# A change to a kernel

A Trainium2 kernel in raw Bass. Each change is traced through the code before it is run; then its result is given, and at the end why.

## The inputs

From the reference program:

~~~python
D_MODEL = 1024
BATCH = 1
SEQ = 256
DEPTH = 2
D_MIX = D_MODEL
SB_HEAD_DIM = 64
SB_HEADS = (D_MIX // 2) // SB_HEAD_DIM
SB_WIDTH = SB_HEADS * SB_HEAD_DIM
SB_BLOCK = 128
GLA_HEADS = 4
GLA_DV = (D_MIX // 2) // GLA_HEADS
GLA_DK = GLA_DV // 2
GLA_K_WIDTH = GLA_HEADS * GLA_DK
GLA_V_WIDTH = GLA_HEADS * GLA_DV
GLA_RANK = 16
GLA_GATE_NORM = 16.0
GLA_CHUNK = 64
D_IN_PROJ = 3 * SB_WIDTH + 2 * GLA_K_WIDTH + 2 * GLA_V_WIDTH + GLA_RANK
N_GROUPS = 4
EXPERTS_PER_GROUP = 8
TOP_K_IN_GROUP = 2
D_EXPERT = 256
N_MOD = 6
EPS = 1e-6
MIX_WIDTH = D_MODEL
LRU_WIDTH = MIX_WIDTH // 2
LRU_BLOCKS = 8
LRU_BLOCK_DIM = LRU_WIDTH // LRU_BLOCKS
CONV_WIDTH = 4
LRU_C = 8.0
N_HEADS = 8
HEAD_DIM = (MIX_WIDTH - LRU_WIDTH) // N_HEADS
N_KV = 2
Q_PER_KV = N_HEADS // N_KV
NSA_WIDTH = N_HEADS * HEAD_DIM
KV_WIDTH = N_KV * HEAD_DIM
N_BRANCHES = 3
CMP_BLOCK = 32
CMP_STRIDE = 16
SEL_BLOCK = 64
SEL_TOPN = 16
WINDOW = 512
Q_BLOCK = 128
FORCE_BONUS = 1e4
NEG = -1e30
PEER_HEADS = 8
def setup_inputs(seed=0):
    out = dict(first_inputs(seed))
    for name, value in second_inputs(seed + 1).items():
        if name != "x":
            out[name + "_2"] = value
    return out
def setup_inputs(seed=0):
    import zlib
    import numpy as np
    out = dict(_drawn_inputs(seed))
    spreads = {}
    factors = {'norm_mix': 2.733,
     'b_gk': 2.932,
     'q_gain': 8.0,
     'k_gain': 4.769,
     'gla_gain': 4.872,
     'b_router_grp': 11.707,
     'b_router_exp': 3.533,
     'lru_ba_2': 28.909,
     'lru_bx_2': 8.0,
     'cmp_pos_k_2': 30.392,
     'cmpk_b1_2': 48.414,
     'cmpk_b2_2': 64.0,
     'cmp_pos_v_2': 4.316,
     'cmpv_b1_2': 6.258,
     'cmpv_b2_2': 4.376,
     'gn_lru_g_2': 14.565,
     'gn_nsa_g_2': 15.355}
    for name, (base, spread) in spreads.items():
        noise = np.random.default_rng([zlib.crc32(name.encode()), seed]).standard_normal(out[name].shape)
        drawn = base * np.exp(spread * noise) if base else spread * noise
        out[name] = __import__('jax').numpy.asarray(drawn.astype(out[name].dtype))
    for name, factor in factors.items():
        out[name] = (out[name] * factor).astype(out[name].dtype)
    return out
~~~

## The kernel

This version passes the check below. Parts that the changes do not touch are left out, as marked.

~~~python
import itertools
import math
from contextlib import ExitStack
import numpy as np
import concourse.bass as bass
from concourse import mybir
F32 = mybir.dt.float32
U32 = mybir.dt.uint32
F32R = mybir.dt.float32r
ACT = mybir.ActivationFunctionType
ALU = mybir.AluOpType
AX = mybir.AxisListType
P = 128
D = 1024
KT = D // P
# ... lines 16 to 18 left out
NMOD = 6
# ... lines 20 to 37 left out
RING = 4
RING_AT = 32768
ARENA = RING_AT + 13824
TMW = 2 * NKV * HD + NH * 3
W1_IN, W1_OUT = 24, 8
LN_BANK = (6, 0)
W1_ORDER = [*range(16), *range(20, 24), *range(16, 20), *range(24, 32)]
ADA_FIRST, ADA_REST = 2 * KT, (NMOD - 2) * KT
ADA_RING, ADA_AT, ADA_HEAD = 6, 29440, 10
MOE_PAIRS = 3 * (NE - EPG)
MOE_RAW = 6
BIG_TILES = 2
TILES = BIG_TILES + NG - 1
SLOTS_N = TILES * P
W2_IN, W2_OUT, W2_Q = 20, 8, 16
P_ORDER = [0, 1, 4, 5, 8, 9, 6, 7, 2, 3]
W2_ORDER = [*(2 * j + q for j in P_ORDER for q in range(2)), *range(W2_IN, W2_IN + W2_OUT)]
OUT_BANK = (4, 5, 0, 1)
EARLY, EARLY_1, LATE = 36, 16, 4
GDEEP = 6
PEER_SLOTS = 2 * PK - EARLY
PEER_STEP = 4
def moe_units():
    units, turn = [], 0
    for j in range(EPG):
        for tile in range(BIG_TILES):
            units.append((turn, 0, j, tile))
        turn += 1
        if j < EPG // 2:
            for s in range(4 * j, 4 * j + 4):
                units.append((turn, 1 + s // EPG, s % EPG, BIG_TILES + s // EPG))
                turn += 1
        else:
            units.append((turn, NG - 1, 2 * (j - EPG // 2), TILES - 1))
            turn += 1
    return units
MU = moe_units()
NU = len(MU)
MU_LAST = {turn: u for u, (turn, _, _, _) in enumerate(MU)}
# ... lines 77 to 82 stand in the diff
        order += [(turn + 2, p) for turn, last in MU_LAST.items() for p in range(2) if u == last and turn + 2 in MU_OF]
        order += [(turn + 2, 2) for turn, last in MU_LAST.items() if u == last + 3 and turn + 2 in MU_OF]
    return order
RT_PE = {"logits": 1, "tokens": 2, "ranks": 3, "tokens_1": 4, "gather": 5, "shares": 11, "selT": 12, "out": 13}
RT_N = 16
GA_N = 6
RT_DVE = {"group": 1, "order": 2, "select": 4, "top": 5, "shares": 6, "cw": 7}
def load_order(order):
    order = list(order)
    for turn in SHARED:
        rest = [pair for pair in order if pair not in ((turn, 0), (turn, 1))]
        at = max(rest.index((turn - 2, 2)) + 1, order.index((turn, 1)) - 1)
        order = rest[:at] + [(turn, 0), (turn, 1)] + rest[at:]
    return order
LOAD_ORDER = load_order(split_order())
MOE_ORDER = [pair for pair in split_order() if pair[0] not in SHARED]
assert MOE_ORDER == [pair for pair in LOAD_ORDER if pair[0] not in SHARED]
MOE_AT = {pair: n for n, pair in enumerate(MOE_ORDER)}
assert len(MOE_ORDER) == MOE_PAIRS
def _layout(items):
    at, out = 0, {}
    for name, n in items:
        out[name] = (at, n)
        at += n
    return out, at
CST, CST_N = _layout([
    ("ident", P), ("ones", P), ("headblk", P), ("sufneg", P), ("negones", P), ("glamask", P), ("iota", P), ("anyc", TT),
])
TAB, TAB_N = _layout([("sbmask", 384), ("alibi0", NH * P), ("alibi1", NH * T), ("alibic", TT * NH * NCP)])
C1, C1_N = _layout([
    ("norm_mix", 8), ("norm_ffn", 8), ("b_ada", 48), ("b_gk", 2), ("q_gain", 1), ("k_gain", 1), ("gla_gain", 1),
])
C2, C2_N = _layout([
    ("b_in", W2_IN), ("conv_w", 16), ("conv_b", LT), ("lru_ba", LT), ("lru_bx", LT), ("lam", LT), ("gn_lru", LT),
    ("gn_nsa", LT), ("ln1_g", 8), ("ln1_b", 8), ("ln2_g", 8), ("ln2_b", 8), ("b1k", 1), ("b1v", 1), ("b2k", 1),
    ("pos_k", CB // 2), ("pos_v", CB // 2),
])
CMPW = 16 * HD
X2, X2_N = _layout([("w1k", CMPW), ("w1v", CMPW), ("w2k", 2 * HD), ("w2v", HD), ("wa", LT * P), ("wx", LT * P)])
SEMS = """x_load cst_load col_load row_load slot_done ada_used ada_acc ada_ps csilu pair_evac x_ready x_part norm_sq
# ... lines 123 to 130 left out
def program(nc, a, out, plan=None, dumps=None):
    plan = plan or [("mix", 0), ("moe", 0), ("mix", 1), ("moe", 1), ("nsa", 0), ("peer", 0), ("nsa", 1), ("peer", 1)]
    ctx = ExitStack()
    with ctx:
        def sb(name, shape, dt=F32):
            return ctx.enter_context(nc.sbuf_tensor(name, shape, dt))
        S = {n: ctx.enter_context(nc.semaphore(n)) for n in SEMS}
# ... lines 138 to 161 left out
        mods = sb("mods", [P, DEPTH, NMOD * KT])
# ... lines 163 to 167 left out
        def c1(l, name, j=0, n=None):
            o, m = C1[name]
            return col1[:, l, o + j:o + (m if n is None else j + n)]
        def c2(l, name, j=0, n=None):
            o, m = C2[name]
            return col2[:, l, o + j:o + (m if n is None else j + n)]
# ... lines 174 to 187 left out
        ADA = area([("ring", (3, D)), ("acc", (NMOD, D))], RING_AT + 4 * SLOT)
        ADA_SLOT = [ADA["ring"][:, n] for n in range(3)] + [arena[:, ADA_AT + D * n:ADA_AT + D * n + D] for n in range(3)]
        M = area([
            ("qk", (8, T)), ("qkn", (8, T)), ("gqk", (4, T)), ("gr", (4, T)), ("sbv", (TT, 512)), ("gv", (TT, 512)),
            ("sq", (8, T)), ("rsq", (8, T)), ("z0", (4 * 384,)), ("e0", (4 * 384,)), ("z1", (4 * 384,)), ("e1", (4 * 384,)),
            ("wglr", (KT, RANK)), ("gk2", (2 * P,)), ("glr", (T,)), ("rs", (T,)), ("mixT", (KT, T)),
# ... lines 194 to 261 left out
        def slot_base():
            at, got = 0, {}
            for k, l in plan:
                got[k, l] = at
                at += {"mix": W1_IN + W1_OUT, "moe": 0, "nsa": W2_IN + W2_OUT, "peer": W2_Q + EARLY + PEER_SLOTS}[k]
            return got, at
        BASE, _ = slot_base()
# ... lines 269 to 280 left out
        SIDX = {s: i for i, s in enumerate(plan)}
        TABS = {s: i for i, s in enumerate([s for s in plan if s[0] in ("mix", "nsa")])}
        SPLIT, at = {}, 0
        for k, l in plan:
            SPLIT[k, l] = at
            at += {"peer": PEER_SLOTS}.get(k, 0)
# ... lines 287 to 317 left out
        def _(sp):
# ... lines 319 to 381 left out
            for q, (kind, l) in enumerate(plan):
# ... lines 383 to 385 left out
                if kind == "mix":
                    if l == 0:
                        sp.wait_ge(S["ada_used"], ADA_HEAD)
                    for j in range(W1_IN + W1_OUT):
# ... lines 390 to 408 left out
        def _(pool):
# ... lines 410 to 468 left out
        def _(act):
            A = nc.scalar.activation
            def root(s, rs, bank, eps):
                act.wait_ge(S["norm_ss"], SIDX[s] + 1)
                A(rs, PS[:, bank, 0:T], ACT.Ln, scale=1.0 / D, bias=eps)
# ... lines 474 to 496 left out
            def mix(l):
                s, n0, p0 = ("mix", l), BASE["mix", l], PAIR["mix", l]
# ... lines 499 to 503 left out
                def evac(j):
                    act.wait_ge(S["slot_done"], n0 + 2 * j + 2)
                    A(dst[j], PS[:, (p0 + j) % 4, :].rearrange("p (a b) -> p a b", b=T), ACT.Copy).then_inc(S["pair_evac"], 1)
# ... lines 507 to 566 left out
                for g in range(2):
                    act.wait_ge(S["pv_mm"], 2 * l + g + 1)
                    A(M["mixT"][:, 2 * g:2 * g + 2], PS[:, 5 + g, :].rearrange("p (a b) -> p a b", b=T), ACT.Copy).then_inc(S["outa_ev"], 1)
            def moe(l):
# ... lines 571 to 581 left out
                def gathered(n):
                    act.wait_ge(S["rt_pe"], RT_N * l + RT_PE["gather"] + n)
                    at, src, plain = gathered_part(n)
                    if plain is not None:
# ... lines 586 to 655 left out
            def nsa(l):
                n0, p0, s = BASE["nsa", l], PAIR["nsa", l], SIDX["nsa", l]
# ... lines 658 to 669 left out
                def exps(u):
                    nh, nk, _ = unit_heads(u)
# ... lines 672 to 684 left out
                def rms(q, bank):
                    act.wait_ge(S["g_ss"], 2 * l + q + 1)
                    A(N["rs"][:, T * q:T * q + T], PS[:, bank, 0:T], ACT.Ln, scale=1.0 / 512, bias=LN_EPS)
# ... lines 688 to 748 left out
            def peer(l):
                n0, p0 = BASE["peer", l], PAIR["peer", l]
                for j in range(PH + 1):
                    if j < PH:
                        act.wait_ge(S["slot_done"], n0 + 2 * j + 2)
                        A(Q["pq"][:, 2 * j:2 * j + 2], bank_pair((p0 + j) % 4), ACT.Copy).then_inc(S["pair_evac"], 1)
# ... lines 755 to 802 left out
                n0 += EARLY
                def step(i, first):
                    for j in range(PEER_STEP):
                        for c in range(2):
                            split_hi(("peer", l), EARLY + 2 * j + c, i, 2)
                        act.wait_ge(S["slot_done"], n0 + 1 if first and j == 0 else n0 + 2 * (PEER_STEP * i + j))
                        act.wait_ge(S["pw_ok"], PK * l + EARLY + PEER_STEP * i + j - 1)
                        A(pb[:, j % 2], PS[:, 4 + j, 0:T], ACT.Copy).then_inc(S["up_lo"], 1)
                        act.wait_ge(S["up_sum"], (PK - EARLY) * l + PEER_STEP * i + j + 1)
                        A(pb[:, j % 2], pb[:, j % 2], ACT.Gelu_apprx_tanh).then_inc(S["gelu_ok"], 1)
                step(0, True)
                with act.Fori(1, (PK - EARLY) // PEER_STEP) as i:
                    step(i, False)
                act.wait_ge(S["slot_done"], BASE_SPLIT["peer", l] + PEER_SLOTS)
                for q in range(2):
                    for t in range(TT):
                        last = A(L_["y"][:, t, 512 * q:512 * q + 512], PS[:, 2 * t + q, :], ACT.Copy)
                    last.then_inc(S["y2_ev"], 1)
                layer_norm(l, 1)
            act.wait_ge(S["col_load"], 48)
            A(csil[:], ccol[:], ACT.Silu).then_inc(S["csilu"], 1)
            fns = {"mix": mix, "moe": moe, "nsa": nsa, "peer": peer}
            for kind, l in plan:
                fns[kind](l)
        @block.vector
        def _(dve):
            V = nc.vector
            def ada(l, n0, n1):
                for n in range(l * (ADA_FIRST + ADA_REST) + n0, l * (ADA_FIRST + ADA_REST) + n1):
                    _, k, m = ada_step(n)
                    dve.wait_ge(ada_ready[n % ADA_RING], 16 * (n // ADA_RING + 1))
                    if k == 0:
                        V.tensor_scalar(ADA["acc"][:, m], ADA_SLOT[n % ADA_RING], csil[:, k:k + 1], None, ALU.mult).then_inc(S["ada_used"], 1)
                    else:
                        if m <= 2 or n == l * (ADA_FIRST + ADA_REST) + n0:
                            dve.drain()
                        V.scalar_tensor_tensor(ADA["acc"][:, m], ADA_SLOT[n % ADA_RING], csil[:, k:k + 1], ADA["acc"][:, m],
                                               ALU.mult, ALU.add).then_inc(S["ada_used"], 1)
                    if n - l * (ADA_FIRST + ADA_REST) + 1 in (KT, ADA_FIRST, ADA_FIRST + ADA_REST):
# ... lines 842 to 848 stand in the diff
                    if m0 <= 3 * q + 1 < m1:
                        V.scalar_tensor_tensor(ga[:, q], mod[:, 24 * q + 8:24 * q + 16], 1.0, c1(l, name), ALU.add, ALU.mult)
                dve.drain()
            def norm(s, rs):
                dve.wait_ge(S["norm_rs"], SIDX[s] + 1)
                for k in range(KT):
                    last = V.tensor_tensor(h[:, k], x[:, k], rs, ALU.mult)
                    if SIDX[s]:
                        last.then_inc(S["scaled"], 1)
            def split_lo(s, n, i=0, per=0):
                m = BASE_SPLIT[s] + n
                dve.wait_ge(S["hi_done"], SPLIT[s] + n + 1 + RING * per * i)
                V.tensor_tensor(w_lo[:, m % RING], ring[:, m % RING], w_hi[:, m % RING].bitcast(F32), ALU.subtract)\
                    .then_inc(S["lo_done"], 1)
            def mix(l):
                s, n0, p0 = ("mix", l), BASE["mix", l], PAIR["mix", l]
                if l == 0:
                    dve.wait_ge(S["csilu"], 1)
                    ada(0, 0, KT)
                    norm(s, M["rs"])
                    ada(0, KT, ADA_FIRST)
                    ada_mod(0, 0, 2, 6)
                    dve.drain().then_inc(S["scaled"], KT)
                else:
                    norm(s, M["rs"])
                rest = iter(range(ADA_FIRST, ADA_FIRST + ADA_REST))
                def ada_part(n):
                    got = list(itertools.islice(rest, n))
                    ada(l, got[0], got[-1] + 1)
                ada_part(4)
                dve.wait_ge(S["gl_ln"], l + 1)
                b0, b1 = G["b0"], G["b1"]
                V.scalar_tensor_tensor(b1.rearrange("p (q c) t -> p q (c t)", q=2), G["gy"], 0.0,
                                       b0.rearrange("p (q c) t -> p q (c t)", q=2), ALU.min, ALU.subtract)
                dve.drain()
                V.tensor_scalar(b0, b1, 1.0 / 16.0, None, ALU.mult)
                d, src, dst = 1, b0, b1
                while d < CHUNK:
                    dve.drain()
# ... lines 888 to 890 left out
                assert src is b0
# ... lines 892 to 900 left out
                dve.wait_ge(S["pair_evac"], p0 + 6)
# ... lines 902 to 916 left out
                    dve.wait_ge(S["ln_ok"], 2 * l + g + 1)
                    V.scalar_tensor_tensor(M[f"e{g}"], M[f"z{g}"], 0.0, M[f"e{g}"], ALU.max, ALU.add).then_inc(S["lf_ok"], 1)
                def argument(g):
                    b = 4 - 4 * g
                    dve.wait_ge(S["suf_mm"], 2 * l + g + 1)
                    V.tensor_tensor(M[f"z{g}"], PS[:, b:b + 3, :].rearrange("p a b -> p (a b)"), M[f"z{g}"], ALU.add).then_inc(S["arg_ok"], 1)
                dve.wait_ge(S["tab_load"], 16 * (TABS["mix", l] + 1))
                masked(0)
                ada_part(3)
                log_fail(0)
                masked(1)
                ada_part(2)
                argument(0)
                log_fail(1)
                ada_part(2)
                dve.wait_ge(S["sc_mm"], l + 1)
                V.tensor_tensor(G["sc"], PS[:, 4:6, :].rearrange("p a (b c) -> p (a b) c", c=P),
                                cc("glamask").unsqueeze(1).to_broadcast([P, 8, P]), ALU.mult).then_inc(S["sc_ok"], 1)
                argument(1)
                dve.wait_ge(S["kv_mm"], l + 1)
                st = G["st"]
                for c in range(NCH - 1):
                    for hh in range(GH):
                        o, q = GDK * (hh % 2), hh // 2
                        b, c0 = 6 - 2 * (c % 2), T * (c // 2)
                        kv = PS[o:o + GDK, b, c0 + P * q:c0 + P * q + P]
                        if c == 0:
                            last = V.tensor_copy(st[o:o + GDK, 0, hh], kv)
                        else:
                            last = V.scalar_tensor_tensor(st[o:o + GDK, c, hh], st[o:o + GDK, c - 1, hh],
                                                          G["eb"][o:o + GDK, 4 * q + c, CHUNK - 1:CHUNK], kv, ALU.mult, ALU.add)
                    if c < NCH - 2:
                        dve.drain()
                last.then_inc(S["states"], 1)
                ada_part(4)
                dve.wait_ge(S["o_rs"], l + 1)
                dve.wait_ge(S["grs"], l + 1)
                o2 = M["qk"][:, 0:4]
# ... lines 955 to 962 stand in the diff
                        last = V.scalar_tensor_tensor(x[:, k], PS[:, (p0 + 8 + j) % 4, T * q:T * q + T],
                                                      mods[:, l, 16 + k:17 + k], x[:, k], ALU.mult, ALU.add)
                    last.then_inc(S["pair_evac"], 1)
                    if l == 0:
                        ada(1, 5 * j, min(5 * j + 5, ADA_FIRST))
                dve.drain().then_inc(S["x_ready"], 1)
            def moe(l):
                norm(("moe", l), E["rs"])
                lg, sc = E["lg"], E["sc"]
                V.memset(lg[:, :, NG:8], NEG)
                V.memset(E["cnt"], -1.0)
                dve.wait_ge(S["rt_pe"], RT_N * l + RT_PE["logits"])
                rt = PS[:, 6, 0:TT * 64].rearrange("p (a b) -> p a b", b=64)
                V.tensor_copy(lg[:, :, 0:NG], rt[:, :, 0:NG])
                V.tensor_copy(lg[:, :, 8:8 + NE], rt[:, :, NG:NG + NE])
                dve.drain()
                for t in range(TT):
                    V.max(E["gm8"][:, t], lg[:, t, 0:8])
                dve.drain()
                for t in range(TT):
                    V.max_index(gi[:, t], E["gm8"][:, t], lg[:, t, 0:8])
                V.tensor_scalar(sc[:, :, 0:1], E["gm8"][:, :, 0:1], -1.0, None, ALU.mult)
                dve.drain()
                V.tensor_copy(E["gf"], gi[:])
                dve.drain()
                io = lambda n: cc("iota")[:, 0:n].unsqueeze(1).to_broadcast([P, TT, n])
                V.tensor_tensor(E["oh"], io(NG), E["gf"][:, :, 0:1].to_broadcast([P, TT, NG]), ALU.is_equal).then_inc(S["rt_dve"], 1)
                def token_rest(t):
                    dve.wait_ge(S["tok_hi"], TT * l + t + 1)
                    V.tensor_tensor(tok_lo[:, t], PS[:, 2 * t:2 * t + 2, :].rearrange("p a b -> p (a b)"), tok_hi[:, t].bitcast(F32),
                                    ALU.subtract).then_inc(S["tok_lo"], 1)
                token_rest(0)
                dve.wait_ge(S["rt_pe"], RT_N * l + RT_PE["ranks"])
                iota, bf, base = cc("iota"), E["bf"], E["base"]
                V.scalar_tensor_tensor(E["cnt"][:, 0:NG], iota[:, 0:NG], -0.125, PS[:, 6, 264:264 + NG], ALU.mult, ALU.add)
                dve.drain()
                V.max(E["cmax"], E["cnt"])
                dve.drain()
                V.max_index(bi[:], E["cmax"], E["cnt"])
                dve.drain()
                V.tensor_copy(bf, bi[:])
                dve.drain()
                V.tensor_scalar(first[:], bf[:, 0:NG], float(EPG), None, ALU.mult).then_inc(S["rt_dve"], 1)
                for i in range(1, NG):
                    V.tensor_scalar(base[:, i - 1], iota[:, 0:NG], bf[:, i:i + 1], float(P * (BIG_TILES + i - 1)), ALU.is_equal, ALU.mult)
                dve.drain()
                V.tensor_tensor(base[:, 0], base[:, 0], base[:, 1], ALU.add)
                dve.drain()
                V.tensor_tensor(base[:, 2], base[:, 2], base[:, 0], ALU.add)
                dve.drain()
                V.tensor_tensor(E["pr"], PS[:, 6, 256:264].rearrange("p (a b) -> p a b", b=NG),
                                base[:, 2].unsqueeze(1).to_broadcast([P, TT, NG]), ALU.add)
                dve.drain()
                V.tensor_tensor(E["pr"], E["pr"], E["oh"], ALU.mult)
                dve.drain()
                V.tensor_reduce(E["pos"], E["pr"], AX.X, ALU.add)
                dve.drain()
                for t in range(TT):
                    V.scalar_tensor_tensor(E["posm"][:, t], iota[:, 0:TILES], -float(P), E["pos"][:, t].to_broadcast([P, TILES]),
                                           ALU.mult, ALU.add)
                dve.drain()
                dve.wait_ge(S["rt_pe"], RT_N * l + RT_PE["tokens_1"])
                for t in range(TT):
                    V.tensor_tensor(sel[:, t, 0:TILES - 1], iota.unsqueeze(1).to_broadcast([P, TILES - 1, P]),
                                    E["posm"][:, t, 0:TILES - 1].unsqueeze(2).to_broadcast([P, TILES - 1, P]), ALU.is_equal)
                    V.tensor_tensor(sel[:, t, TILES - 1].rearrange("p (a b) -> p a b", b=P // 2),
                                    iota[:, 0:P // 2].unsqueeze(1).to_broadcast([P, 2, P // 2]),
                                    E["posm"][:, t, TILES - 1:TILES].unsqueeze(2).to_broadcast([P, 2, P // 2]), ALU.is_equal)\
# ... lines 1031 to 1037 stand in the diff
                                    lg[:, t, 8:8 + NE].rearrange("p (g e) -> p g e", g=NG), ohb, ALU.mult)
                dve.drain()
                for t in range(TT):
                    V.tensor_reduce(E["sel"][:, t], E["tmp"][:, t].rearrange("p (g e) -> p e g", g=NG), AX.X, ALU.add)
                dve.drain()
                for t in range(TT):
                    V.max(E["m8"][:, t], E["sel"][:, t])
                dve.drain()
                for t in range(TT):
                    V.max_index(ii[:, t], E["m8"][:, t], E["sel"][:, t])
                V.tensor_tensor(sc[:, :, 3:4], E["m8"][:, :, 1:2], E["m8"][:, :, 0:1], ALU.subtract)
                dve.drain()
                V.tensor_copy(E["if"], ii[:]).then_inc(S["rt_dve"], 1)
                def gathered(n):
                    dve.wait_ge(S["ga_hi"], GA_N * l + n + 1)
                    at, src, _ = gathered_part(n)
                    V.tensor_tensor(hg_lo[:, at[0], at[1]], src, hg_hi[:, at[0], at[1]].bitcast(F32), ALU.subtract).then_inc(S["ga_lo"], 1)
                def weights_lo(turn, p):
                    n = MOE_AT[turn, p]
                    for q in range(2):
                        m = 2 * n + q
                        dve.wait_ge(S["mo_hi"], 2 * MOE_PAIRS * l + m + 1)
                        hi, lo = (dn_hi[:, turn % 2, q], dn_lo[:, turn % 2, q]) if p == 2 else \
                            (gu_hi[:, turn % 2, 2 * p + q], gu_lo[:, turn % 2, 2 * p + q])
                        V.tensor_tensor(lo, raw[:, m % MOE_RAW], hi.bitcast(F32), ALU.subtract).then_inc(S["mo_lo"], 1)
                gathered(0)
                gathered(1)
                weights_lo(0, 0)
                weights_lo(0, 1)
                gathered(2)
                gathered(3)
                gathered(4)
                dve.wait_ge(S["rt_exp"], l + 1)
                V.tensor_scalar(sc[:, :, 4:5], sc[:, :, 2:3], 1.0, None, ALU.add)
                dve.drain()
                V.tensor_tensor(sc[:, :, 4:5], sc[:, :, 4:5], sc[:, :, 1:2], ALU.mult)
                dve.drain()
                V.reciprocal(sc[:, :, 5:6], sc[:, :, 4:5])
                dve.drain()
# ... lines 1077 to 1142 left out
            def nsa(l):
                n0, p0 = BASE["nsa", l], PAIR["nsa", l]
# ... lines 1145 to 1166 left out
                for j in range(2):
                    dve.wait_ge(S["pair_evac"], p0 + j + 1)
# ... lines 1169 to 1199 left out
                def highest(u):
                    br, t, par = UNITS[u]
                    nh, nk, _ = unit_heads(u)
# ... lines 1203 to 1211 left out
                def shares(u):
                    br, t, par = UNITS[u]
                    nh, nk, _ = unit_heads(u)
# ... lines 1215 to 1221 left out
                def windows(q, name):
                    dve.wait_ge(S["pair_evac"], p0 + 7 + q)
# ... lines 1224 to 1278 left out
                dve.wait_ge(S["pair_evac"], p0 + 10)
# ... lines 1280 to 1296 left out
            def peer(l):
                n0 = BASE_SPLIT["peer", l]
                v, iu, wk = Q["v"], Q["iu"], Q["wk"]
                def top16(rows):
                    for val, _, src, _ in rows:
# ... lines 1302 to 1307 left out
                    for val, _, _, work in rows:
                        V.max(val[:, 8:16], work)
                    dve.drain()
                    for val, idx, _, work in rows:
# ... lines 1312 to 1391 left out
                        b = PEER_STEP * i + (EARLY + j)
                        for c in range(2):
                            split_lo(("peer", l), EARLY + 2 * j + c, i, 2)
                        f = pb[:, j % 2]
                        dve.wait_ge(S["up_lo"], (PK - EARLY) * l + PEER_STEP * i + j + 1)
                        V.tensor_tensor(f, f, PS[:, 4 + j, T:2 * T], ALU.add).then_inc(S["up_sum"], 1)
                        dve.wait_ge(S["gelu_ok"], PK * l + b + 1)
                        dve.wait_ge(S["slot_done"], n0 + j - 1 if first and j < 2 else n0 + 2 * (PEER_STEP * i + j) - 1)
                        g = GT[:, b] if isinstance(b, int) else GT[:, bass.ds(b, 1)].rearrange("p b t -> p (b t)")
                        V.tensor_tensor(f, f, g, ALU.mult)
                        dve.drain()
                        share(f, j)
                step(0, True)
                with dve.Fori(1, (PK - EARLY) // PEER_STEP) as i:
                    step(i, False)
                dve.wait_ge(S["slot_done"], BASE_SPLIT["peer", l] + PEER_SLOTS - 1)
                V.tensor_tensor(x[:], x_hi.bitcast(F32), x_lo.bitcast(F32), ALU.add)
                dve.drain()
                for j in range(4):
                    dve.wait_ge(S["y2t"], 4 * l + j + 1)
                    V.scalar_tensor_tensor(x[:, 2 * j:2 * j + 2], x[:, 2 * j:2 * j + 2], ALPHA,
                                           PS[:, 4 + j, :].rearrange("p (b c) -> p b c", c=T), ALU.mult, ALU.add).then_inc(S["z2_ok"], 1)
                dve.drain()
                layer_norm(l, 1)
            fns = {"mix": mix, "moe": moe, "nsa": nsa, "peer": peer}
            dve.wait_ge(S["cst_load"], 16)
            for kind, l in plan:
                fns[kind](l)
        @block.tensor
        def _(pe):
            mm = nc.tensor.matmul
            def mm3(dst, w, m, start, stop):
                mm(dst, w[0], m[0], start=start, stop=False)
                mm(dst, w[0], m[1], start=False, stop=False)
                return mm(dst, w[1], m[0], start=False, stop=stop)
            def filler(n, bank):
                for _ in range(n):
                    mm(PS[:, bank, 0:P], ident, ones, start=True, stop=True)
            def wait_split(s, m, i=0, per=0):
# ... lines 1431 to 1448 stand in the diff
                    for q in range(2):
                        s = n0 + 2 * j + q
                        wait_slot(pe, s)
                        for k in range(KT):
                            if ready and j + q == 0:
# ... lines 1454 to 1460 stand in the diff
                    s = n0 + i
                    wait_slot(pe, s)
                    for q in range(2):
                        for t in range(TT):
                            last = mm(PS[:, 3 + 4 * t, :], h[:, 2 * i + q, P * t:P * t + P], ring[:, s % RING, 512 * q:512 * q + 512],
                                      start=i + q == 0, stop=i == 3 and q == 1)
                    last.then_inc(S["slot_done"], 1)
            def mix(l):
                s, n0, p0 = ("mix", l), BASE["mix", l], PAIR["mix", l]
                for j in range(4):
                    squares(s, M["sq"], j)
                if l == 0:
                    ada_cols(0, 0, 1, 6)
                    ada_cols(0, 1, 2, 6)
                pe.wait_ge(S["aux1_load"], 32 * (l + 1))
                for k in range(KT):
                    pe.wait_ge(S["chunk_ok"], KT * SIDX[s] + k + 1)
                    last = mm(PS[0:RANK, 4, 0:T], M["wglr"][:, k], h[:, k], start=k == 0, stop=k == KT - 1)
                last.then_inc(S["glr_mm"], 1)
                q_, k_, v_ = M["qkn"][:, 0:4], M["qkn"][:, 4:8], M["sbv"]
                def scores(g):
                    b = 4 - 4 * g
                    def near(par):
                        for i in (par, par + 2):
                            o, t = SBD * par, 2 * g + i // 2
                            last = mm(PS[:, b + par, T * (i // 2):T * (i // 2) + T], k_[o:o + SBD, t, 0:P], q_[o:o + SBD, t, :], start=True, stop=True)
                        return last
                    def far(par):
                        for i in (par, par + 2):
                            o, t = SBD * par, 2 * g + i // 2
                            last = mm(PS[:, b + 2, P * (2 * par + i // 2):P * (2 * par + i // 2) + P], k_[o:o + SBD, t, P:T], q_[o:o + SBD, t, P:T],
                                      start=True, stop=True)
                        return last
                    far(0).then_inc(S["z_mm"], 1)
                    near(1)
                    near(0)
                    pe.wait_ge(S["z_mm"], 2 * (2 * l + g) + 1)
                    far(1).then_inc(S["z_mm"], 1)
# ... lines 1499 to 1516 left out
                for j in pairs(n0, p0, 8, h):
# ... lines 1518 to 1536 left out
                pe.wait_ge(S["pair_evac"], p0 + 7)
                scores(1)
                suffix(0)
                pe.wait_ge(S["pair_evac"], p0 + 8)
# ... lines 1541 to 1543 left out
                for hh in range(GH):
                    o, q = GDK * (hh % 2), hh // 2
                    for t in range(TT):
                        r = 4 * (hh % 2) + hh // 2 * 2 + t
                        last = mm(PS[:, 4 + r // 4, P * (r % 4):P * (r % 4) + P], G["ki"][o:o + GDK, q, P * t:P * t + P],
                                  G["qd"][o:o + GDK, q, P * t:P * t + P], start=True, stop=True)
                last.then_inc(S["sc_mm"], 1)
                suffix(1)
                pe.wait_ge(S["gv_ev"], l + 1)
                pe.wait_ge(S["sc_ok"], l + 1)
                for c in range(NCH - 1):
                    r0, t = CHUNK * (c % 2), c // 2
                    b, c0 = 6 - 2 * (c % 2), T * (c // 2)
                    for hh in range(GH):
                        o, q = GDK * (hh % 2), hh // 2
                        last = mm(PS[o:o + GDK, b, c0 + P * q:c0 + P * q + P],
                                  G["kend"][r0:r0 + CHUNK, 2 * t + q, o:o + GDK], M["gv"][r0:r0 + CHUNK, t, GDV * hh:GDV * hh + GDV],
                                  start=True, stop=True)
                last.then_inc(S["kv_mm"], 1)
                token_major(n0 + 20, 0, 2)
                pe.wait_ge(S["states"], l + 1)
                pe.wait_ge(S["arg_ok"], 2 * l + 2)
                for hh in range(GH):
                    o, q = GDK * (hh % 2), hh // 2
                    for t in range(TT):
                        r = 2 * hh + t
                        b, c0 = r // 4, P * (r % 4)
                        chunks = [c for c in (2 * t, 2 * t + 1) if c]
                        rs = 4 * (hh % 2) + hh // 2 * 2 + t
                        mm(PS[:, b, c0:c0 + P], M["gv"][:, t, GDV * hh:GDV * hh + GDV], G["sc"][:, rs], start=True, stop=False)
                        for c in chunks:
                            last = mm(PS[:, b, c0 + CHUNK * (c % 2):c0 + CHUNK * (c % 2) + CHUNK], G["st"][:, c - 1, hh],
                                      G["qd"][:, q, CHUNK * c:CHUNK * c + CHUNK], start=False, stop=c == chunks[-1])
                last.then_inc(S["o_mm"], 1)
                token_major(n0 + 20, 2, 4)
                pe.wait_ge(S["o_sq"], l + 1)
                for b in range(2):
                    last = mm(PS[:, 1 + b, :], ones, M["rsq"][:, 2 * b:2 * b + 2], start=True, stop=True)
                last.then_inc(S["o_ss"], 1)
# ... lines 1583 to 1596 stand in the diff
                for k in range(KT):
                    dst = PS[:, k // 2, T * (k % 2):T * (k % 2) + T]
                    for tile in range(BIG_TILES):
                        for part in (yb_hi, yb_lo):
                            mm(dst, part[:, tile, P * k:P * k + P], selT[:, tile],
                               start=k % 2 == 0 and tile == 0 and part is yb_hi, stop=False, skip_group_check=True)
                    for i in range(NG - 2):
                        pe.wait_ge(S["ys_ev"], 2 * l + i + 1)
                        mm(dst, ysm[:, i, P * k:P * k + P], selT[:, BIG_TILES + i].bitcast(F32), start=False, stop=False, skip_group_check=True)
            def moe(l):
# ... lines 1607 to 1613 stand in the diff
                    return nc.tensor.transpose(PS[:, 2 * t + k // 4, P * (k % 4):P * (k % 4) + P], h[:, k, P * t:P * t + P], ident)
                for k in range(KT):
                    pe.wait_ge(S["chunk_ok"], KT * SIDX[s] + k + 1)
                    for t in range(TT):
                        last = mm(PS[:, 6, 64 * t:64 * t + NG + NE], h[:, k, P * t:P * t + P], E["wr"][:, k], start=False, stop=k == KT - 1,
                                  skip_group_check=True)
                    if k < KT - 1:
                        turn_token(0, k)
                last.then_inc(S["rt_pe"], 1)
                turn_token(0, KT - 1).then_inc(S["rt_pe"], 1)
                pe.wait_ge(S["rt_dve"], 7 * l + RT_DVE["group"])
                oh = E["oh"]
                both = oh.rearrange("p a b -> p (a b)")
                mm(PS[:, 6, 256:256 + 2 * NG], ones, both, start=True, stop=False, skip_group_check=True)
                mm(PS[:, 6, 256:256 + 2 * NG], cc("sufneg"), both, start=False, stop=False, skip_group_check=True)
                for c0 in (256 + NG, 256 + 2 * NG):
                    mm(PS[:, 6, c0:c0 + NG], ones, oh[:, 0], start=False, stop=False, skip_group_check=True)
                mm(PS[:, 6, 256 + 2 * NG:256 + 3 * NG], ones, oh[:, 1], start=False, stop=True, skip_group_check=True).then_inc(S["rt_pe"], 1)
                for k in range(KT):
# ... lines 1633 to 1640 stand in the diff
                    for p, part in enumerate((tok_hi, tok_lo)):
                        for t in range(TT):
                            if n == 0:
                                pe.wait_ge(S["rt_dve"], 7 * l + RT_DVE["select"] - 1 + t)
                                pe.wait_ge(S["tok_lo" if p else "tok_hi"], TT * l + t + 1)
                            for i, k in enumerate(range(ks.start, ks.stop)):
                                if n < 2:
                                    dst = PS[:, k // 2, T * (k % 2):T * (k % 2) + T]
                                else:
                                    dst = PS[:, (4, 0, 2, 4)[n - 2] + i, 0:SLOTS_N - T]
                                first_ = p == 0 and t == 0 and (n >= 2 or k % 2 == 0)
                                last = mm(dst, part[:, t, P * k:P * k + P], sel[:, t, tiles], start=first_, stop=p == 1 and t == TT - 1,
                                          skip_group_check=True)
                    last.then_inc(S["rt_pe"], 1)
                gather(0)
                gather(1)
                pe.wait_ge(S["rt_dve"], 7 * l + RT_DVE["top"])
                gather(2)
                pe.wait_ge(S["ga_lo"], GA_N * l + 1)
                gather(3)
                pe.wait_ge(S["ga_lo"], GA_N * l + 2)
                gather(4)
                filler(12, 7)
                u0 = NU * l
                def hidden_ready(u):
                    if MU[u][0] in SHARED:
                        pe.wait_ge(S["hht_hi"], u0 + u + 1)
                    else:
                        pe.wait_ge(S["hht_lo"], (NU - len(SHARED)) * l + len([v for v in MU[:u + 1] if v[0] not in SHARED]))
                for u in range(NU + 2):
                    if u < NU:
                        turn, place, e, tile = MU[u]
                        b, c0 = turn % 2, P * tile
                        if u == 0:
                            pe.wait_ge(S["ga_lo"], GA_N * l + 2)
                        elif turn in SHARED:
                            pe.wait_ge(S["pair_gu"], 16 * 8 * (len(SHARED) * l + SHARED[turn] + 1))
                        else:
                            pe.wait_ge(S["mo_lo"], 2 * (MOE_PAIRS * l + MOE_AT[turn, 1] + 1))
# ... lines 1680 to 1692 left out
                        for p0, p1 in () if turn in SHARED else ((0, 1), (1, 2)) if u == 0 else ((0, 2),):
                            if u == 0:
                                pe.wait_ge(S["mo_lo"], 2 * (MOE_PAIRS * l + MOE_AT[turn, p0] + 1))
                            for k in range(KT):
                                w = (gu_hi[:, b, 2 * p0:2 * p1, P * k:P * k + P], gu_lo[:, b, 2 * p0:2 * p1, P * k:P * k + P])
                                last = mm3(dst[:, 2 * p0:2 * p1], (hg_hi[:, k, c0:c0 + P], hg_lo[:, k, c0:c0 + P]), w, k == 0, k == KT - 1)
# ... lines 1699 to 1764 left out
            def nsa(l):
                n0, p0, s = BASE["nsa", l], PAIR["nsa", l], SIDX["nsa", l]
# ... lines 1767 to 1816 left out
                def scores(u):
                    br, t, par = UNITS[u]
                    nh, nk, _ = unit_heads(u)
                    b = unit_bank(u)
                    pe.wait_ge(S["pair_evac"], p0 + 5 + br)
# ... lines 1822 to 1852 left out
                def sums(q, bank):
                    pe.wait_ge(S["g_sq"], 2 * l + q + 1)
                    for t in range(LT):
                        last = mm(PS[:, bank, 0:T], ones, N["sq"][:, 4 * q + t], start=t == 0, stop=t == LT - 1)
# ... lines 1857 to 1865 left out
                for i in range(W2_IN):
                    j, q = i // 2, i % 2
                    if q == 0 and p0 + j >= 2:
                        pe.wait_ge(S["pair_evac"], p0 + j - 1)
# ... lines 1870 to 1908 left out
                pe.wait_ge(S["pair_evac"], p0 + 10)
# ... lines 1910 to 1929 left out
                filler(9, 2)
            def peer(l):
                n0, p0, s = BASE["peer", l], PAIR["peer", l], SIDX["peer", l]
                def scores(hd):
                    pe.wait_ge(S["pair_evac"], p0 + hd + 1)
# ... lines 1935 to 1941 left out
                for j in pairs(n0, p0, W2_Q // 2, x, ("peer", l)):
# ... lines 1943 to 2027 left out
                if l + 1 < DEPTH:
                    filler(9, 2)
# ... lines 2030 to 2044 left out
    before = np.where(i < j, 0.0, NEG)
# ... lines 2046 to 2066 left out
def _tiles(w):
    L, _, n = w.shape
    return w.reshape(L, KT, P, n // P, P).transpose(0, 3, 2, 1, 4).reshape(L, n // P, P, SLOT)
def _rows(w):
    L = w.shape[0]
# ... lines 2072 to 2074 left out
def kernel(**inputs):
# ... lines 2076 to 2078 left out
    L = DEPTH
# ... lines 2080 to 2149 left out
~~~

## The check

Each version is built for the chip and then run in the instruction-level simulator with its race detector on. The run must end, and the outputs must be finite and agree with the reference within bounds. A version can fail by a data race, a semaphore race, a deadlock, NaN or inf, wrong values, a read of memory that it has not written, or a refusal by the build. The simulator fills memory that was never written with NaN and refuses most reads of bytes that still belong to an earlier tile. The race detector takes semaphore waits and drains, with what follows from them, as order. Queue order serves between TensorE's matmuls and transposes, except in the row-tile case below; on another engine it does not order a compute instruction's write after an earlier compute instruction's read, whatever the distance. It also counts as data races, when nothing orders them, two engines on one PSUM bank and 32-partition quadrant, reads included; two matmuls from different row tiles of one tiling mode into one bank and quadrant; and two Pool instructions in which different Q7 cores both read or both write the same 16 partitions, the cores being counted from each operand's start partition. A wait on an engine's compute instruction covers its earlier compute instructions. Most reads of SBUF or PSUM bytes last written under another tensor's name are refused, padding included.

## Change 1, to the kernel above

~~~diff
--- before.py
+++ after.py
@@ -77,6 +77,7 @@
 MU_OF = {turn: (place, e) for turn, place, e, _ in MU}
 SHARED = {turn: n for n, turn in enumerate(turn for turn, (place, _) in MU_OF.items() if place == NG - 1)}
 SPLIT_EXPERTS = len(MU_OF) - len(SHARED)
+ADA_CALLS = [(0, 1), (0, 2), (0, 3), (0, NMOD), (1, 1), (1, 2), (1, 3), (1, NMOD)]
 def split_order():
     order = [(0, 0), (0, 1), (0, 2), (1, 0), (1, 1), (1, 2)]
     for u in range(NU + 3):
@@ -842,7 +843,7 @@
                         dve.drain().then_inc(S["ada_acc"], 1)
             def ada_mod(l, m0, m1, bank):
                 mod, ga = mods[:, l], gas[:, l]
-                dve.wait_ge(S["ada_ps"], 3 * l + min(m1, 3))
+                dve.wait_ge(S["ada_ps"], ADA_CALLS.index((l, m1)) + 1)
                 V.tensor_tensor(mod[:, KT * m0:KT * m1], PS[:, bank, KT * m0:KT * m1], c1(l, "b_ada", KT * m0, KT * (m1 - m0)), ALU.add)
                 dve.drain()
                 for q, name in ((0, "norm_mix"), (1, "norm_ffn")):
@@ -955,8 +956,10 @@
                 V.scalar_tensor_tensor(o2, o2, c1(l, "gla_gain"), M["rsq"][:, 4:8], ALU.mult, ALU.mult)
                 dve.drain()
                 V.tensor_tensor(M["mixT"][:, 4:8], o2, M["gr"], ALU.mult).then_inc(S["mixb_ok"], 1)
-                ada_mod(l, 2, NMOD, 7)
+                ada_mod(l, 2, 3, 4)
                 for j in range(4):
+                    if j == 2:
+                        ada_mod(l, 3, NMOD, 5)
                     dve.wait_ge(S["slot_done"], n0 + W1_IN + 2 * j + 2)
                     for q in range(2):
                         k = 2 * j + q
@@ -1031,7 +1034,7 @@
                         .then_inc(S["rt_dve"], 1)
                 token_rest(1)
                 if l == 0:
-                    ada_mod(1, 0, 2, 5)
+                    ada_mod(1, 0, 2, 4)
                 for t in range(TT):
                     ohb = E["oh"][:, t].unsqueeze(2).to_broadcast([P, NG, EPG])
                     V.tensor_tensor(E["tmp"][:, t].rearrange("p (g e) -> p g e", g=NG),
@@ -1431,18 +1434,23 @@
                 pe.wait_ge(S["lo_done"], SPLIT[s] + m - BASE_SPLIT[s] + 1 + RING * per * i)
             def parts(m, c0, c1):
                 return w_hi[:, m % RING, c0:c1], w_lo[:, m % RING, c0:c1]
-            def ada_cols(l, m0, m1, bank):
+            def ada_steps(l, m0, m1, bank):
                 pe.wait_ge(S["ada_acc"], 3 * l + min(m1, 3))
                 for j in range(KT * m0, KT * m1):
                     last = mm(PS[:, bank, j:j + 1], ADA["acc"][:, j // KT, P * (j % KT):P * (j % KT) + P], ones[:, 0:1], start=True, stop=True)
-                last.then_inc(S["ada_ps"], 1)
+                    if j == KT * m1 - 1:
+                        last.then_inc(S["ada_ps"], 1)
+                    yield j
+            def ada_cols(l, m0, m1, bank):
+                for _ in ada_steps(l, m0, m1, bank):
+                    pass
             def squares(s, sq, j, bank=7):
                 pe.wait_ge(S["norm_sq"], 4 * SIDX[s] + j + 1)
                 for k in (2 * j, 2 * j + 1):
                     last = mm(PS[:, bank, 0:T], ones, sq[:, k], start=k == 0, stop=k == KT - 1)
                 if j == 3:
                     last.then_inc(S["norm_ss"], 1)
-            def pairs(n0, p0, n, rhs, ready=None):
+            def pairs(n0, p0, n, rhs, ready=None, between=None):
                 for j in range(n):
                     if p0 + j >= 4:
                         pe.wait_ge(S["pair_evac"], p0 + j - 3)
@@ -1454,7 +1462,12 @@
                                 wait_x(pe, ready, k)
                             last = mm(PS[:, (p0 + j) % 4, T * q:T * q + T], ring[:, s % RING, P * k:P * k + P], rhs[:, k],
                                       start=k == 0, stop=k == KT - 1)
+                            if between and k < KT - 1:
+                                next(between.get(2 * j + q, iter(())), None)
                         last.then_inc(S["slot_done"], 1)
+                        if between and between.get(2 * j + q) is not between.get(2 * j + q + 1):
+                            for _ in between.get(2 * j + q, ()):
+                                pass
                     yield j
             def token_major(n0, i0, i1):
                 for i in range(i0, i1):
@@ -1583,14 +1596,15 @@
                 pe.wait_ge(S["sbv_ev"], l + 1)
                 heads(0)
                 heads(1)
-                ada_cols(l, 2, NMOD, 7)
                 pe.wait_ge(S["outa_ev"], 2 * (l + 1))
                 pe.wait_ge(S["mixb_ok"], l + 1)
-                for j in pairs(n0 + W1_IN, p0 + 8, 4, M["mixT"]):
+                rest = ada_steps(l, 3, NMOD, 5)
+                between = {0: ada_steps(l, 2, 3, 4), 1: rest, 2: rest, 3: rest}
+                if l == 0:
+                    between[7] = ada_steps(1, 0, 1, 4)
+                for j in pairs(n0 + W1_IN, p0 + 8, 4, M["mixT"], between=between):
                     if j:
                         squares(("moe", l), E["sq"], j - 1)
-                if l == 0:
-                    ada_cols(1, 0, 1, 5)
                 squares(("moe", l), E["sq"], 3)
             def scatter_first(l):
                 pe.wait_ge(S["yb_lo"], (BIG_TILES + 1) * l + BIG_TILES)
@@ -1607,7 +1621,7 @@
                 s = ("moe", l)
                 pe.wait_ge(S["rt_load"], 16 * (l + 1))
                 pe.wait_ge(S["row_load"], 16)
-                filler(12, 4)
+                filler(12, 5)
                 for t in range(TT):
                     mm(PS[:, 6, 64 * t:64 * t + NG + NE], ones[0:1, :], row[:, l, 0:NG + NE], start=t == 0, stop=False, skip_group_check=True)
                 def turn_token(t, k):
@@ -1633,8 +1647,8 @@
                     last = turn_token(1, k)
                 last.then_inc(S["rt_pe"], 1)
                 if l == 0:
-                    ada_cols(1, 1, 2, 5)
-                filler(6, 4)
+                    ada_cols(1, 1, 2, 4)
+                filler(6, 5)
                 def gather(n):
                     ks, cols = gathered_part(n)[0]
                     tiles = slice(0, BIG_TILES) if n < 2 else slice(BIG_TILES, TILES)
~~~

### Trace

1. Hunks in order.
 - `ADA_CALLS` is a new list of eight (layer, end-module) pairs.
 - `ada_mod` waits on `ada_ps` by index in that list.
 - DVE `mix`: `ada_mod(l, 2, NMOD, 7)` splits into (2,3) on bank 4 before the loop and (3,6) on bank 5 at `j == 2`.
 - DVE `moe`: the layer 1 call reads bank 4 instead of 5.
 - PE: `ada_cols` becomes the generator `ada_steps`, with a wrapper that drains it.
 - `pairs` gains `between`, consumed between matmuls.
 - PE `mix`: the ada matmuls move into the output projection, on banks 4 and 5, with (1,0,1) in output slot 7.
 - PE `moe`: fillers go to bank 5, and `ada_cols(1, 1, 2, 4)` to bank 4.

2. Does the `ada_ps` numbering match the PE order? Increments run: (0,0,1) gives 1, (0,1,2) gives 2, (0,2,3) in slot 0 gives 3, (0,3,6) in slots 1 to 3 gives 4, (1,0,1) in slot 7 gives 5, (1,1,2) in `moe` gives 6, (1,2,3) gives 7, (1,3,6) gives 8. DVE waits: `ada_mod(0,0,2,6)` index of (0,2) plus 1 = 2; (0,2,3) gives 3; (0,3,6) gives 4; (1,0,2) gives 6; then 7 and 8. All agree, and only PE increments.

3. Generator trips. Slot 0: `if between and k < KT - 1` calls `next` seven times, yielding j=16..22. At slot end, `between.get(0) is not between.get(1)`, so the drain runs j=23 with its increment. `rest` has 24 items (24..47): 7 each in slots 1, 2 and 3 makes 21; slots 1 and 2 see the same object next and skip the drain; slot 3 against `None` drains the last 3 and increments at j=47. Slots 4 to 6 use an empty iterator; the slot 6 drain takes `between.get(6, ())`, which is empty. Slot 7 runs 7 and drains the eighth. In layer 1, slot 7 has no entry. No item is lost or repeated.

4. Is `last` in `pairs` disturbed? The generator has its own local `last`, so `slot_done` stays on the k=7 projection matmul, before the drained ada matmuls. Accumulation groups: projection uses banks (p0+8+j)%4, thus 0..3, and ada uses 4 and 5. By the Trainium skill's PSUM page a start flag clears written bits only in the bank it writes, so an interleaved `start=True` cannot break the open group. Earlier ada columns in bank 4 or 5 keep their data, since only bits are cleared.

5. Are the sums ready? `ada_steps` waits `3 * l + min(m1, 3)`: 3 for both layer 0 calls, 4 for (1,0,1), 5 for (1,1,2). The third increment comes when the 32 rest steps end. Printed `ada_part` calls sum to 15; the other parts stand in left-out lines. No `ada_part` call appears after `mixb_ok`, and the passing code then waited straight for the columns, so all 32 lie before it.

6. Deadlock between DVE and PE in the projection? DVE j=0 needs `ada_ps` 3 (end of slot 0) and slots 0 and 1. PE slots 0 and 1 wait on the ring, not on DVE's j=0; their `pair_evac` bound is p0+5+j, at most p0+8. After pair 1 PE waits in `squares(..., 0)` for `norm_sq`, which follows DVE's j=0 update. DVE j=1 needs slot 3, then runs `ada(1, 5, 10)`, passing step 8 and raising `ada_acc` to 4. DVE j=2 first needs `ada_ps` 4, raised at the end of slot 3, before PE reaches `squares(..., 0)`. PE slot 7 needs `ada_acc` 4, from j=1. No cycle among these. The ada loads feeding steps 48 to 57 are issued in left-out lines; DVE consumes these on its j=0 and j=1 trips, before it needs slots 6 or 7. Nothing printed makes those loads wait for slot 7.

7. Bank 5 ownership in `mix`. ACT reads `PS[:, 5 + g, :]` for `mixT`; PE waits `outa_ev` 2*(l+1) before the pairs, so writes in slots 1 to 3 follow. DVE reads bank 5 at j=2 after `ada_ps` 4. The next PE write there is `filler(12, 5)` in `moe`; before it PE waited `norm_sq` for `squares(..., 3)`, which needs x chunks 6 and 7, updated by DVE after that read. The evacuation in `ada_mod` ends with `dve.drain()`. Ordered.

8. Bank 4 ownership in `mix`. DVE reads `sc` (waited as `sc_ok`) and kv with c=1, since `6 - 2 * (c % 2)` is 4 (waited as `states`). Later printed PE work uses banks 0, 1, 2, 3, 7 and, through `heads`, the banks evacuated as 5 and 6. The body of `heads` is left out; its printed evacuation names no bank 4. DVE reads columns 16..23 after `ada_ps` 3. PE rewrites bank 4 in slot 7, columns 0..7, after `ada_acc` 4, which DVE raises by a drain later than that read. Closed by `dve.drain().then_inc(S["ada_acc"], 1)`.

9. Do columns 0..7 of bank 4 survive until read in `moe(0)`? Fillers moved to bank 5; `turn_token` writes banks 0 to 3, logits and ranks bank 6, gathers 0 and 1 banks 0 to 3. `ada_cols(1, 1, 2, 4)` adds columns 8..15. Gather 2 starts at bank 4, but PE first waits `RT_DVE["top"]`, incremented at `E["if"]`, after `ada_mod(1, 0, 2, 4)`. `filler(6, 5)` runs on another bank than that read. No conflict.

10. Are `mods` ready where used? The x update reads columns 16..23, exactly m=2, drained before j=0. `ga[:, 1]` reads 32..39, written by the (3,6) call since 3 <= 4 < 6, with a drain before. The (2,3) call meets neither gain test. Columns 24..39 serve the FFN norm, whose `norm` follows on DVE after j=2.

11. Does `ADA["acc"]` get overwritten under the later PE reads? The first 16 steps of layer 1 fall in modules 0 and 1; PE reads modules 2..5 in slots 0 to 3. Layer 1's rest steps come after DVE waited `ada_ps` 4. For slot 7, module 0 was finished by step 7 and later steps move to module 1. Whether another area's load covers the accumulators stands in left-out lines; layer 1's sums must live there across this span anyway.

12. Bank 7 loses the ada columns and keeps `squares`; `token_major` also writes it, before the printed `sbv_ev` wait. Operands are legal: one-column fp32 matmuls, as before, into PSUM.

13. No printed line gives a fault. The riskiest access is the slot 7 write into bank 4 after DVE's read of module 2, closed by the `ada_acc` 4 wait; the remaining risk lies in unseen load gating. Forecast: it passes.

Verdict before the run: it passes the check (chance of passing: 86 in 100).

### Result

The version passed the check. It also gave the right result on a Trainium2 chip.

## Why change 1 passed

A near version deadlocked:

~~~text
DeadlockException: Deadlock detected!
simulate(): machine quiescent with 53 timeline(s) still parked — deadlock:
  core 0 I-12579: parked on SemWait { wait: SyncWait { sync_type: semaphore, id: 156, ant_name: Some("rt_dve"), wait_mode: sem_ge_imm, wait_value: Some(5), wait_reg: None }, receive_overhead_ns: 29 }
  core 0 I-12598: 
~~~

From that version to this one:

~~~diff
--- before.py
+++ after.py
@@ -1466,6 +1466,7 @@
                                 next(between.get(2 * j + q, iter(())), None)
                         last.then_inc(S["slot_done"], 1)
-                        for _ in between.get(2 * j + q, ()) if between and (2 * j + q + 1) not in between else ():
-                            pass
+                        if between and between.get(2 * j + q) is not between.get(2 * j + q + 1):
+                            for _ in between.get(2 * j + q, ()):
+                                pass
                     yield j
             def token_major(n0, i0, i1):
~~~

The riskiest place is the end of each slot in `pairs`. `next` runs only for `k < KT - 1`, seven times a slot, while `ada_steps(l, 2, 3, 4)` yields eight columns and increments `ada_ps` only when the last is issued. The increment therefore depends on the drain under `between.get(2 * j + q) is not between.get(2 * j + q + 1)`, which holds wherever the next slot's entry is a different object: in layer 0 after slots 0, 3 and 7, and after slot 6, where there is nothing to drain.

The near version drained only when `(2 * j + q + 1) not in between`. Key 1 is present, so slot 0 never issued column 23 or its increment. Counting on from 2, slot 3 gives 3, slot 7 gives 4 and `ada_cols(1, 1, 2, 4)` gives 5. The two DVE waits in the projection, 3 and 4, are met one increment late. `ada_mod(1, 0, 2, 4)` waits for `ADA_CALLS.index((1, 2)) + 1`, which is 6, so DVE stops before the increment at `V.tensor_copy(E["if"], ii[:])`.

The message shows a wait on `rt_dve` for 5. That is `7 * l + RT_DVE["top"]` at layer 0, likely PE's wait before `gather(2)`. The rule comes from the code: every entry of `ADA_CALLS` needs its own increment, because a wait value counts the entries up to its own.

The trace in hindsight. Step 3 decided it by running the slots: seven columns plus a drained eighth in slot 0, 21 plus 3 across slots 1 to 3, seven plus one in slot 7. Step 2 supplied the matching values 1 to 8. Steps 5, 6, 8 and 11 rested partly on left-out lines: the remaining `ada_part` calls, the gating of the ada loads, the body of `heads`, and whether other loads cover the accumulators. The pass settles these doubts for the simulated run, and the chip run gave the right result too.

To carry over. When a generator's steps are interleaved into another loop and its last step carries a semaphore increment, count its items against the slots and check that it is exhausted wherever the next slot takes a different generator, not merely where the next slot has none.
